# A change to a kernel

A Trainium2 kernel in raw Bass. Each change is traced through the code before it is run; then its result is given, and at the end why.

## The inputs

From the reference program:

~~~python
D_MODEL = 2048
BATCH = 1
SEQ = 256
DEPTH = 2
MLA_HEADS = 8
Q_LORA = 512
KV_LORA = 512
NOPE_DIM = 128
ROPE_DIM = 64
V_DIM = 128
ROPE_THETA = 10000.0
DIL_HEADS = 8
DIL_HEAD_DIM = 128
DIL_BRANCHES = ((128, 1), (512, 4), (2048, 16))
DIL_WIDTH = DIL_HEADS * DIL_HEAD_DIM
BLK = 128
IN_COLS = Q_LORA + KV_LORA + ROPE_DIM + 3 * DIL_WIDTH
MIX_WIDTH = MLA_HEADS * V_DIM + DIL_WIDTH
S5_GROUP = 16
S5_GROUPS = D_MODEL // S5_GROUP
S5_STATE = 64
FFN_HIDDEN = -(-8 * D_MODEL // (3 * 256)) * 256
PLE_DIM = 256
DEEPNORM_ALPHA = (2.0 * DEPTH) ** 0.25
DEEPNORM_BETA = (8.0 * DEPTH) ** -0.25
NEG = -1e30
kernel_name = 'hybrid_mla_dilated_s5_block'
~~~

The reference program's inputs, by name, type and shape:

~~~text
x: float32 [1, 256, 2048]
p: float32 [2, 1, 256, 256]
positions: int32 [1, 256]
attn_w_in: float32 [1, 2048, 4160]
mla_q_norm: float32 [1, 512]
mla_w_q_b: float32 [1, 512, 1536]
mla_kv_norm: float32 [1, 512]
mla_w_kv_b: float32 [1, 512, 2048]
attn_w_out: float32 [1, 2048, 2048]
s5_a_re: float32 [1, 128, 64]
s5_a_im: float32 [1, 128, 64]
s5_log_dt: float32 [1, 128]
s5_b_re: float32 [1, 128, 64, 16]
s5_b_im: float32 [1, 128, 64, 16]
s5_c_re: float32 [1, 128, 16, 64]
s5_c_im: float32 [1, 128, 16, 64]
s5_d: float32 [1, 2048]
s5_w_glu: float32 [1, 2048, 4096]
ln1_g: float32 [2, 2048]
ln1_b: float32 [2, 2048]
ffn_w_in: float32 [2, 2048, 11264]
ffn_w_out: float32 [2, 5632, 2048]
ple_w: float32 [2, 256, 2048]
ple_gate_w: float32 [2, 2048, 2048]
ln2_g: float32 [2, 2048]
ln2_b: float32 [2, 2048]
~~~

## The kernel

This version passes the check below. Parts that the changes do not touch are left out, as marked.

~~~python
from contextlib import ExitStack
import numpy as np
import concourse.bass as bass
from concourse import mybir
F32 = mybir.dt.float32
F32R = mybir.dt.float32r
I32 = mybir.dt.int32
ALU = mybir.AluOpType
ACT = mybir.ActivationFunctionType
AX_X = mybir.AxisListType.X
P = 128
TOK = 256
TT = TOK // P
D = 2048
KT = D // P
WB = 512
RING = 4
LAT = 512
HEADS = 8
HD = 128
ROPE = 64
# ... lines 22 to 25 left out
LAYERS = 2
ALPHA = float((2.0 * LAYERS) ** 0.25)
MLA_SCALE = float((HD + ROPE) ** -0.5)
DIL_SCALE = float(HD ** -0.5)
SLOPES = [2.0 ** (-(h + 1)) for h in range(HEADS)]
# ... lines 31 to 34 left out
PW = 2 * GROUP
# ... lines 36 to 57 left out
def build(nc, t, out):
    KB = 1024
    base = 16512
    with ExitStack() as ctx:
        def at(name, shape, kb, dt=F32):
            return nc.alloc_sbuf_tensor_at(name, shape, dt, offset=base + int(kb * KB))
        def sem(name):
            return ctx.enter_context(nc.semaphore(name))
# ... lines 66 to 68 left out
        XH = at("x_hi", [P, KT, TOK], 48, F32R)
        XL = at("x_lo", [P, KT, TOK], 64, F32R)
        RES = at("res", [P, TT, D], 80)
        GB = at("gb", [P, 2, D], 96)
# ... lines 73 to 83 left out
        VM = at("v_mla", [P, TT, HEADS * HD], 160)
        STG = at("stage", [P, 2, TT, WB], 168)
# ... lines 86 to 89 left out
        CS = at("cos_sin", [P, 2, TT, HALF], 189)
        AT = at("angle_tmp", [P, 4, TT, HALF], 190)
# ... lines 92 to 105 left out
        CH = [at(f"chain{h}", [P, SLOTS // 2, PAIRS], 8 - 8 * h) for h in range(2)]
        U4 = at("u_by_pair", [P, 4, KT, SLOTS], 96)
        UT = at("u", [P, KT, SUB, SLOTS], 144)
        Z = at("z", [P, 8, WB], 144)
        slot_kb = [160, 164, 48, 64, 52, 68, 56, 72, 60, 76, 168, 172, 176, 180]
        TS = [at(f"s5_table{n}", [P, 4, 2, P], kb) for n, kb in enumerate(slot_kb)]
# ... lines 112 to 117 stand in the diff
        B2 = at("dil_bias_rest", [P, HEADS - 2, 3 * P], 55)
        CM = at("causal", [P, 3 * P], 195.5)
        GT = at("gated", [P, 2, TT, 256], 197)
        AB = at("a_bar", [P, KT, 2, 2, 4], 201)
        PH = at("p_hi", [P, 2, TOK], 202, F32R)
        PLO = at("p_lo", [P, 2, TOK], 204, F32R)
        BS = at("bn_stats", [P, TT, 8, 6], 206)
        MV = at("mean_var", [P, TT, 2], 206.5)
        SC = at("small", [P, 24], 206.625)
        SI = at("small_int", [P, 8], 206.75, I32)
# ... lines 128 to 133 stand in the diff
        Y = PS[:, 6:8, :]
        def head_bank(h, n):
            return PS[:, 4 + h % 4, 0:n]
        coef_dram = nc.dram_tensor("s5_coef_dram", (PAIRS, SUB * 2 * P), F32, kind="Internal").ap()
        e_dram = nc.dram_tensor("s5_e_dram", (KT, P, 4 * 2 * P), F32, kind="Internal").ap()
        c_dram = nc.dram_tensor("s5_c_dram", (KT, P, 4 * 2 * P), F32, kind="Internal").ap()
        def tile_of(row):
            return row // 2 + KT // 2 * (row % 2)
        raw_full = [sem(f"raw_full{s}") for s in range(RING)]
        hi_ready, lo_ready, w_used = sem("hi_ready"), sem("lo_ready"), sem("w_used")
        x_in = [sem(f"x_in{n}") for n in range(4)]
        bias_in = sem("bias_in")
        ident_in, p_in, p1_in, const_in, gb_in, late_in = sem("ident_in"), sem("p_in"), sem("p1_in"), sem("const_in"), sem("gb_in"), sem("late_in")
        acc_free = sem("acc_free")
        turn_done = sem("turn_done")
        turn_hi = sem("turn_hi")
        turned = sem("turned")
        staged, rotated, kpe_out, kpe_turned = sem("staged"), sem("rotated"), sem("kpe_out"), sem("kpe_turned")
        key_turned, qp_turned = sem("key_turned"), sem("qp_turned")
        v_step = sem("v_step")
        sq_sum = sem("sq_sum")
        trig = sem("trig")
        s_done, s_masked, nmax, p_exp, p_ready = sem("s_done"), sem("s_masked"), sem("nmax"), sem("p_exp"), sem("p_ready")
        p_turned, pt_ready, pv_done, mix_hi, mix_ready = sem("p_turned"), sem("pt_ready"), sem("pv_done"), sem("mix_hi"), sem("mix_ready")
# ... lines 158 to 163 stand in the diff
        e_raw = [sem("e_raw0"), sem("e_raw1")]
        e_stored, e_free, e_step = [sem("e_stored0"), sem("e_stored1")], [sem("e_free0"), sem("e_free1")], sem("e_step")
        c_raw, bt_raw, skip_in, c_stored, c_step, bt_step = sem("c_raw"), sem("bt_raw"), sem("skip_in"), sem("c_stored"), sem("c_step"), sem("bt_step")
        k_done, k_out = sem("k_done"), sem("k_out")
        gain_set, hat_dve, hat_act, u_turned, u_dve, u_act = sem("gain_set"), sem("hat_dve"), sem("hat_act"), sem("u_turned"), sem("u_dve"), sem("u_act")
        u_moved, u4_dve, u4_act, slot_zero, h_norm = sem("u_moved"), sem("u4_dve"), sem("u4_act"), sem("slot_zero"), sem("h_norm")
        ts_in = [sem(f"ts_in{n}") for n in range(14)]
        e_done, e_out, square, joined, grown, even_out = sem("e_done"), sem("e_out"), sem("square"), sem("joined"), sem("grown"), sem("even_out")
        scan = [sem("scan_low"), sem("scan_high")]
        y_done, z_act, z_hi, z_split = sem("y_done"), sem("z_act"), sem("z_hi"), sem("z_split")
        stored = sem("stored")
        TG = {}
        n = 0
        for name, count in [("x", 8), ("p0", 1), ("lat", 4), ("qk", 8),
                            ("ln10", 8), ("hid0", FA + FB), ("p1", 1), ("ln11", 8),
                            ("hid1", FA + FB)]:
            TG[name] = n
            n += count
        HG = {}
        n = 0
        for name, count in [("x", 8), ("p0", 1), ("lat", 4), ("ln10", 8), ("hid0", FA + FB), ("p1", 1), ("ln11", 8),
                            ("hid1", FA + FB)]:
            HG[name] = n
            n += count
        def quarter_normed(eng, n_):
            eng.wait_ge(ln_quarter, n_)
# ... lines 190 to 193 left out
        def _(sp):
            xv = t["x"].rearrange("(t p) n -> p t n", p=P)
            def load_x(q4):
                cols = slice(WB * q4, WB * (q4 + 1))
                sp.dma_start(RES[:, :, cols], xv[:, :, cols]).then_inc(x_in[q4], 16)
            load_x(0)
            load_x(1)
            def load(w, local, c, coef, i, width):
                if c >= RING:
                    sp.wait_ge(lo_ready, lin(c - RING + 1, coef, i))
                src = w[bass.ds(lin(local, coef, i), 1)].rearrange("a p (k n) -> (a p) k n", k=2)
                sp.dma_start(RAW[:, c % RING, :, 0:width], src).then_inc(raw_full[c % RING], 16)
# ... lines 206 to 280 left out
            for q4 in range(4):
                quarter_normed(sp, 12 + q4 + 1)
                cols = slice(WB * q4, WB * (q4 + 1))
                sp.dma_start(ov[:, :, cols], RES[:, :, cols]).then_inc(stored, 16)
            sp.wait_ge(stored, 64)
        @block.tensor
        def _(pe):
            def chunk(c, coef, i, hi, lo, kt, depth, acc, width=WB):
                pe.wait_ge(lo_ready, lin(c + 1, coef, i))
                s = c % RING
                for k in range(2):
                    for q in range(TT):
                        cols = slice(q * P, (q + 1) * P)
# ... lines 294 to 299 left out
            def chunk_by_feature(c, coef, i, hi, lo, kt, depth, acc):
                pe.wait_ge(lo_ready, lin(c + 1, coef, i))
                s = c % RING
                for k in range(2):
                    for m in range(4):
                        rows = slice(P * m, P * (m + 1))
# ... lines 306 to 315 left out
            def turn(g, src, col, coef=0, i=None):
                if g >= 2:
                    pe.wait_ge(turned, lin(g - 1, coef, i))
                for k in range(2):
                    for q in range(TT):
                        last = pe.transpose(TP[:, g % 2, k, q * P:(q + 1) * P],
                                            src[:, q, col + k * P:col + (k + 1) * P], ID[:])
                last.then_inc(turn_done, 1)
            pe.wait_ge(ident_in, 16)
            def fill(out, count):
                for _ in range(count):
                    pe.matmul(out, ID[:], ID[:], start=True, stop=True)
            fill(Y[:, 1, 0:P], 6)
            def turn_x(g):
                if g % 2 == 0:
                    pe.wait_ge(x_in[g // 2], 16)
                turn(TG["x"] + g, RES[:], 256 * g)
            turn_x(0)
            turn_x(1)
            fill(Y[:, 1, 0:P], 10)
            _, per, c0, b0 = PHASES["win"]
            for b in range(8):
                acc_ready(b0 + b)
                for j in range(per):
                    if b == 0:
                        if j < 6:
                            turn_x(j + 2)
                        elif j == 6:
# ... lines 344 to 349 stand in the diff
                        first = TG["lat"] + 2 * (b - 1) if b <= 2 else TG["qk"] + 2 * (b - 3)
                        for g in range(2):
                            turn(first + g, STG[:, (b - 1) % 2], 256 * g)
            _, _, c0, b0 = PHASES["kpe"]
            acc_ready(b0)
            pe.wait_ge(lo_ready, c0 + 1)
            w_hi, w_lo = (w[:, c0 % RING].rearrange("p k n -> p (k n)") for w in (WH, WL))
            for k in range(KT):
                o, cols = A[0:ROPE, b0 % 2, 0, 0:TOK], slice(ROPE * k, ROPE * (k + 1))
                pe.matmul(o, w_hi[:, cols], XH[:, k, :], start=(k == 0), stop=False)
                pe.matmul(o, w_lo[:, cols], XH[:, k, :], start=False, stop=False)
                last = pe.matmul(o, w_hi[:, cols], XL[:, k, :], start=False, stop=(k == KT - 1))
            last.then_inc(w_used, 1)
            def turn_kpe():
                pe.wait_ge(kpe_out, 1)
                for q in range(TT):
                    first = WB // 2 + q * P
                    last = pe.transpose(Y[:, 0, ROPE * q:ROPE * (q + 1)], STG[0:ROPE, 0, 1, first:first + P], ID[0:ROPE, 0:ROPE])
                last.then_inc(kpe_turned, 1)
            QB = PHASES["qb"]
            def turn_key():
# ... lines 371 to 373 left out
                for q in range(TT):
                    last = pe.transpose(A[:, b % 2, 0, q * P:(q + 1) * P], STG[:, 0, q, 0:P], ID[:])
# ... lines 376 to 393 left out
            def scores(h):
# ... lines 395 to 399 left out
                for q in range(TT):
                    cols = slice(0, P) if q == 0 else slice(P, 3 * P)
                    keys = slice(0, (q + 1) * P)
                    rows = slice(q * P, (q + 1) * P)
# ... lines 404 to 433 left out
            def mix_chunk(j):
# ... lines 435 to 437 left out
                chunk(c0 + j, 0, None, XH, XL, 2 * j, KT, b0 % 2)
            pe.wait_ge(turned, TG["ln10"])
# ... lines 440 to 452 left out
                mix_chunk(j)
                for s in steps:
                    attention_step(s)
            for b in range(1, 4):
                acc_ready(b0 + b)
# ... lines 458 to 463 stand in the diff
                    if b < 2:
                        pe.wait_ge(acc_free, b0 - 1 + b)
# ... lines 466 to 487 stand in the diff
                        pe.transpose(Y[:, 0, n_ * PAIRS:(n_ + 1) * PAIRS], S5[:, 8 + n_, :], ID[0:PAIRS, 0:PAIRS])
                    for n_ in range(2):
                        pe.transpose(Y[:, 1, n_ * PAIRS:(n_ + 1) * PAIRS], S5[:, 6 + n_, :], ID[0:PAIRS, 0:PAIRS])
                    pe.transpose(Y[:, 1, 2 * PAIRS:2 * PAIRS + 2 * KT], S5[0:2 * KT, 29, :],
                                 ID[0:2 * KT, 0:2 * KT]).then_inc(ab_turned, 1)
                def response(it):
# ... lines 494 to 498 left out
                    for a in range(8):
                        o = Y[32 * (a % 4):32 * (a % 4) + 32, it % 2, P * (a // 4):P * (a // 4 + 1)]
# ... lines 501 to 503 left out
                def hidden_turn(b, coef=0, i=None):
                    done = (FA + FB) * layer + b
                    pe.wait_ge(hid_ready, lin(done + 1, coef, i))
                    turn(TG[f"hid{layer}"] + b, GT[:, 1], 0, coef, i)
                for part, n_in, first in (("A", FA, 0), ("B", FB, FA)):
# ... lines 509 to 519 left out
                    for b in range(4):
                        acc_ready(b0 + b)
                        for j in range(per):
                            if b == 0 and j == per - 1:
                                pe.wait_ge(turned, TG[f"hid{layer}"] + first + n_in)
                            elif b == 0 and j == 0:
                                pe.wait_ge(turned, TG[f"hid{layer}"] + first + n_in - 1)
# ... lines 527 to 535 left out
            pe.wait_ge(turned, TG["p1"])
# ... lines 537 to 547 left out
            for h in range(2):
                pe.wait_ge(u_dve, 4 * (h + 1))
                pe.wait_ge(u_act, 4 * (h + 1))
                for s in range(SUB):
                    for a in range(4):
                        rows = slice(PW * a, PW * (a + 1))
# ... lines 554 to 576 left out
            for row in range(KT):
                for lag in range(SUB):
                    for a in range(4):
                        rows = slice(PW * a, PW * (a + 1))
# ... lines 581 to 594 left out
            def first_chunk(j):
# ... lines 596 to 599 left out
                chunk(c0 + j, 0, None, XH, XL, 2 * j, KT, b0 % 2)
# ... lines 601 to 607 left out
            turn(TG["p1"], PK[:], 0)
            def glu(k, i):
# ... lines 610 to 612 left out
                for j in range(per):
                    chunk(c0 + per * k + j, 2 * per, i, XH, XL, 2 * j, KT, (b0 + k) % 2)
            blocks(pe, 8, glu)
            feed_forward(1)
        @block.scalar
        def _(act):
            act.dma_start(ID[:], t["ident"]).then_inc(ident_in, 16)
            for dst, name in [(CM[:], "causal"), (PI[:], "pos")]:
                act.dma_start(dst, t[name]).then_inc(const_in, 16)
            act.dma_start(B0[:], t["dil_bias"][:, 0:2]).then_inc(const_in, 16)
# ... lines 623 to 628 stand in the diff
                act.wait_ge(raw_full[s], lin(16 * (c // RING + 1), 16 * coef // RING, i))
                if c >= RING:
                    act.wait_ge(w_used, lin(c - RING + 1, coef, i))
                act.activation(WH[:, s, :, 0:width], RAW[:, s, :, 0:width], ACT.Copy).then_inc(hi_ready, 1)
            def hi_turned(g, dst, coef=0, i=None):
                act.wait_ge(turn_done, lin(g + 1, coef, i))
                act.activation(dst, TP[:, g % 2], ACT.Copy).then_inc(turn_hi, 1)
# ... lines 636 to 639 left out
            def stage(m, name, b, parity):
                end(name, b)
                if m >= 2:
                    pass
                act.activation(STG[:, m % 2], A[:, parity], ACT.Copy).then_inc(staged, 1)
            def win_end(b):
# ... lines 646 to 652 stand in the diff
                        act.activation(GTf[:, WB * q:WB * (q + 1)], A[:, b % 2, q], ACT.Square,
                                       accum_out=SC[:, 2 * b + q:2 * b + q + 1]).then_inc(sq_sum, 1)
                elif b < 6:
                    act.wait_ge(turn_done, TG["lat"] + 2 * (b - 1))
                    act.activation(STG[:, b % 2], A[:, b % 2], ACT.Copy).then_inc(staged, 1)
                else:
                    act.activation(VD[:, :, (b - 6) * WB:(b - 5) * WB], A[:, b % 2], ACT.Copy).then_inc(acc_free, 1)
            for b in range(8):
                for j in range(8):
                    if b == 0:
                        hi_turned(TG["x"] + j, XH[:, 2 * j:2 * j + 2, :])
                    hi(8 * b + j)
                    if b == 0 and j == 7:
                        hi_turned(TG["p0"], PH[:])
                    if j == 4 and b:
                        win_end(b - 1)
                    if b == 3 and j == 6:
                        act.wait_ge(trig, 1)
                        act.activation(CS[:, 1], AT[:, 0], ACT.Sin).then_inc(trig, 1)
                        act.activation(CS[:, 0], AT[:, 0], ACT.Sin, scale=0.5).then_inc(trig, 1)
                    if b >= 1 and j == 7 and b <= 2:
                        for g in range(2):
                            n_ = 2 * (b - 1) + g
                            hi_turned(TG["lat"] + n_, LH[:, 2 * n_:2 * n_ + 2, :])
# ... lines 677 to 680 left out
            def up_end(b):
# ... lines 682 to 684 left out
                if b == 2:
                    act.wait_ge(key_turned, 1)
                    dst, src = STG[:, 0], A[:, block_ % 2]
                elif b < 5:
                    first = 4 * (b % 3)
                    dst = (QN if b < 2 else KN)[:, first:first + 4, :].rearrange("p h n -> p (h n)")
                    src = A[:, block_ % 2].rearrange("p t n -> p (t n)")
                else:
                    dst, src = VM[:, :, (b - 5) * WB:(b - 4) * WB], A[:, block_ % 2]
                act.activation(dst, src, ACT.Copy).then_inc(acc_free, 1)
# ... lines 695 to 700 left out
            def exps(h):
# ... lines 702 to 704 left out
                scale = DIL_SCALE if h < HEADS else MLA_SCALE
                for q in range(TT):
                    cols = slice(0, P) if q == 0 else slice(P, 3 * P)
                    act.activation(PR[:, h % 2, cols], SM[:, h % 2, cols], ACT.Exp, bias=MX[:, h % 2, q:q + 1],
                                   scale=scale, accum_out=MX[:, h % 2, 2 + q:3 + q]).then_inc(p_exp, 1)
# ... lines 710 to 714 left out
            def mix_high(h):
                act.wait_ge(pv_done, h + 1)
                act.activation(XH[:, h, :], head_bank(h, TOK), ACT.Copy).then_inc(mix_hi, 1)
            for s in range(2 * HEADS + 3):
# ... lines 719 to 724 left out
                if s < 2 * HEADS:
                    exps(s)
                    hi(QB[2] + 7 + s)
            for c in range(c0 + 9, c0 + 32):
                hi(c)
            def norm_part(n_):
                act.wait_ge(ln_scalars, n_ + 1)
                for q4 in range(1, 4):
                    part = RES[:, 1, WB * q4:WB * (q4 + 1)]
                    act.activation(part, part, ACT.Identity, bias=SC[:, 23:24], scale=SC[:, 17:18]).then_inc(ln_act, 1)
            def feed_forward(layer):
                _, _, c0, b0 = PHASES[f"ple{layer}"]
# ... lines 737 to 752 stand in the diff
                    n_ = 4 * layer + b
                    if n_:
                        act.wait_ge(acc_free, PHASES[f"gate{layer}"][3] + b)
                    act.activation(GT[:, :, :, :].rearrange("p a t n -> p t a n"),
                                   A[:, (PHASES[f"gate{layer}"][3] + b) % 2].rearrange("p t (a n) -> p t a n", a=2),
                                   ACT.Sigmoid).then_inc(gate_act, 1)
                for b in range(1, 4):
                    for j in range(8):
                        hi(g0 + 8 * b + j)
# ... lines 762 to 771 left out
                def hidden_hi(b, coef=0, i=None):
                    k = b if b < FA else b - FA
                    hi_turned(TG[f"hid{layer}"] + b, HH[:, bass.ds(lin(2 * k, 2 * coef, i), 2), :], coef, i)
# ... lines 775 to 801 left out
            act.wait_ge(ln_scalars, 2)
            for n_ in (0, 2, 1, 3):
                part = RES[:, 1, WB * n_:WB * (n_ + 1)]
                act.activation(part, part, ACT.Identity, bias=SC[:, 23:24], scale=SC[:, 17:18]).then_inc(hat_act, 1)
            act.wait_ge(gain_set, 1)
            for b in (1, 3, 5, 7):
                act.wait_ge(u_turned, b + 1)
                for k in range(2):
                    f = tile_of(2 * b + k)
                    act.activation(UT[:, 2 * b + k].rearrange("p s n -> p (s n)"), PS[:, b, TOK * k:TOK * (k + 1)], ACT.Identity,
                                   bias=GC[:, 1, f:f + 1], scale=GC[:, 0, f:f + 1]).then_inc(u_act, 1)
# ... lines 813 to 835 left out
            def z_high(b):
# ... lines 837 to 839 left out
                act.activation(XH[:, 2 * b:2 * b + 2, :].rearrange("p k n -> p (k n)"), Z[:, b, :], ACT.Copy).then_inc(z_hi, 1)
# ... lines 841 to 869 left out
        def _(dve):
            step = [0]
            def link(ins):
                ins.then_inc(v_step, 1)
                step[0] += 1
                dve.wait_ge(v_step, step[0])
            def lo(c, coef=0, i=None, width=WB):
                s = c % RING
                dve.wait_ge(hi_ready, lin(c + 1, coef, i))
                if c >= RING:
                    dve.wait_ge(w_used, lin(c - RING + 1, coef, i))
                dve.tensor_tensor(WL[:, s, :, 0:width], RAW[:, s, :, 0:width], WH[:, s, :, 0:width].bitcast(F32),
                                  ALU.subtract).then_inc(lo_ready, 1)
            hg = [0]
            def lo_turned(g, n_hi, hi_ap, lo_ap, coef=0, i=None):
                dve.wait_ge(turn_hi, lin(n_hi + 1, coef, i))
                dve.tensor_tensor(lo_ap, TP[:, g % 2], hi_ap.bitcast(F32), ALU.subtract).then_inc(turned, 1)
            def whole_turned(g, dst, src=None):
                dve.wait_ge(turn_done, g + 1)
                dve.tensor_copy(dst, TP[:, g % 2] if src is None else src).then_inc(turned, 1)
# ... lines 890 to 892 left out
            def rsqrt(v, y, tmp, n_):
                half = SI[:, 0:n_]
                link(dve.tensor_scalar(half, v.bitcast(I32), 1, None, ALU.logical_shift_right))
                link(dve.tensor_scalar(y.bitcast(I32), half, -1.0, float(0x5F3759DF), ALU.mult, ALU.add))
                for _ in range(3):
                    link(dve.scalar_tensor_tensor(tmp, y, -0.5, y, ALU.mult, ALU.mult))
# ... lines 899 to 905 stand in the diff
                c3 = float(np.round((two_pi - c1 - c2) * 2 ** 25) / 2 ** 25)
                c4 = float(np.float32(two_pi - c1 - c2 - c3))
                link(dve.tensor_copy(SC[:, 8:10], PI[:]))
                for q in range(TT):
                    link(dve.tensor_scalar(AT[:, 0, q], AT[:, 3, q], SC[:, 8 + q:9 + q], None, ALU.mult))
                r, n_ = AT[:, 0], AT[:, 1]
                link(dve.tensor_scalar(n_, r, 1.0 / two_pi, ROUND, ALU.mult, ALU.add))
                link(dve.tensor_scalar(n_, n_, -ROUND, None, ALU.add))
                for c in (c1, c2, c3, c4):
                    link(dve.scalar_tensor_tensor(r, n_, -c, r, ALU.mult, ALU.add))
                dve.tensor_scalar(r, r, float(np.float32(3.1415925)), -float(np.float32(3.1415925)), ALU.min,
                                  ALU.max).then_inc(trig, 1)
            def cosine():
                dve.wait_ge(trig, 3)
                link(dve.tensor_tensor(CS[:, 0], CS[:, 0], CS[:, 0], ALU.mult))
                link(dve.tensor_scalar(CS[:, 0], CS[:, 0], -2.0, 1.0, ALU.mult, ALU.add))
            def rotate(src, dst, heads, half):
                first, second, op = [(0, 1, ALU.subtract), (1, 0, ALU.add)][half]
                cos = CS[:, 0].unsqueeze(2).broadcast_to([P, TT, heads, HALF])
                sin = CS[:, 1].unsqueeze(2).broadcast_to([P, TT, heads, HALF])
                tmp = GTf[:, 512:512 + TT * heads * HALF].rearrange("p (t h n) -> p t h n", t=TT, h=heads)
                link(dve.tensor_tensor(tmp, src[:, :, :, second], sin, ALU.mult))
                link(dve.tensor_tensor(dst[:, :, :, first], src[:, :, :, first], cos, ALU.mult))
# ... lines 929 to 971 left out
            dve.wait_ge(turn_done, TG["ln10"])
            dve.tensor_copy(STG[0:ROPE, 0, 1, WB // 2:WB], A[0:ROPE, PHASES["kpe"][3] % 2, 0, 0:TOK]).then_inc(kpe_out, 1)
# ... lines 974 to 1000 left out
            def mask_and_max(h):
# ... lines 1002 to 1006 left out
                scale = DIL_SCALE if h < HEADS else MLA_SCALE
                bias = B0[:, h] if h < 2 else B2[:, h - 2] if h < HEADS else CM[:]
                dve.tensor_tensor(SM[:, h % 2], head_bank(h, 3 * P), bias, ALU.add).then_inc(s_masked, 1)
# ... lines 1010 to 1014 left out
                dve.tensor_scalar(MX[:, h % 2, 0:2], SC[:, 12:14], -scale, None, ALU.mult).then_inc(nmax, 1)
# ... lines 1016 to 1024 left out
            def mix_low(h):
                dve.wait_ge(mix_hi, h + 1)
                dve.tensor_tensor(XL[:, h, :], head_bank(h, TOK), XH[:, h, :].bitcast(F32), ALU.subtract).then_inc(mix_ready, 1)
# ... lines 1028 to 1040 left out
            def add_stats(b, q, width, n_):
                return dve.bn_stats(BS[:, q, n_, :], RES[:, q, width * b:width * (b + 1)])
            def wout_end(b):
                end("wout", b)
                cols = slice(WB * b, WB * (b + 1))
                dve.scalar_tensor_tensor(RES[:, :, cols], RES[:, :, cols], ALPHA, A[:, (PHASES["wout"][3] + b) % 2],
                                         ALU.mult, ALU.add).then_inc(acc_free, 1)
                dve.wait_ge(acc_free, PHASES["wout"][3] + b + 1)
                for q in range(TT):
                    last = add_stats(b, q, WB, b)
                last.then_inc(v_step, 1)
                step[0] += 1
            for b in range(4):
                for j in range(8):
                    if 8 * b + j >= 10:
                        lo(c0 + 8 * b + j)
                    if b and j == 4:
                        wout_end(b - 1)
            def norm_scalars(n_):
                dve.wait_ge(v_step, step[0])
                for q in range(TT):
                    last = dve.bn_aggr(MV[:, q, :], BS[:, q, 0:n_, :].rearrange("p a b -> p (a b)"))
                link(last)
                link(dve.tensor_scalar(SC[:, 18:20], MV[:, :, 1], 1e-5, None, ALU.add))
                rsqrt(SC[:, 18:20], SC[:, 16:18], SC[:, 20:22], 2)
                dve.scalar_tensor_tensor(SC[:, 22:24], MV[:, :, 0], -1.0, SC[:, 16:18], ALU.mult, ALU.mult).then_inc(ln_scalars, 1)
# ... lines 1067 to 1085 stand in the diff
                ln1, ln2 = 2 * layer, 2 * layer + 1
# ... lines 1087 to 1109 stand in the diff
                    dve.scalar_tensor_tensor(RES[:, :, cols], RES[:, :, cols], ALPHA, PL[:, :, cols], ALU.mult,
                                             ALU.add).then_inc(acc_free, 1)
# ... lines 1112 to 1117 stand in the diff
                    part, k = ("A", b) if b < FA else ("B", b - FA)
                    bb = PHASES[f"in{part}{layer}"][3] + k
                    done = (FA + FB) * layer + b
                    dve.wait_ge(silu_done, lin(done + 1, coef, i))
                    dve.wait_ge(turn_done, lin(TG[f"hid{layer}"] + b, coef, i))
                    dve.tensor_tensor(GT[:, 1], A[:, bb % 2, :, 256:512], GT[:, 0],
# ... lines 1124 to 1129 left out
                def hidden_lo(b, coef=0, i=None):
                    k = b if b < FA else b - FA
                    rows = bass.ds(lin(2 * k, 2 * coef, i), 2)
                    lo_turned(TG[f"hid{layer}"] + b, HG[f"hid{layer}"] + b, HH[:, rows, :],
                              HL[:, rows, :], coef, i)
                def out_end(part, b, stats):
                    bb = PHASES[f"out{part}{layer}"][3] + b
                    end(f"out{part}{layer}", b)
                    cols = slice(WB * b, WB * (b + 1))
                    dve.tensor_tensor(RES[:, :, cols], A[:, bb % 2], RES[:, :, cols], ALU.add).then_inc(acc_free, 1)
                    if stats:
                        dve.wait_ge(acc_free, bb + 1)
                        for q in range(TT):
# ... lines 1143 to 1145 left out
                def transition():
# ... lines 1147 to 1151 left out
                    dve.tensor_copy(GC[:].rearrange("p c k -> p (c k)"), Y[:, 1, 2 * PAIRS:2 * PAIRS + 2 * KT]).then_inc(gain_set, 1)
# ... lines 1153 to 1174 left out
                def input_matrix(n, j, tile, coef=0, i=None):
# ... lines 1176 to 1196 left out
                    elif j == 6:
                        dve.wait_ge(e_step, lin(6 * tile + 5, 6 * coef, i))
                        dve.tensor_tensor(er, er, cr, ALU.subtract).then_inc(e_step, 1)
# ... lines 1200 to 1205 left out
                def output_power(it, n):
# ... lines 1207 to 1209 left out
                    if n == 0:
                        dve.wait_ge(c_raw, 16 * (it + 1))
                        ins = dve.tensor_tensor(CT[:], cr, re, ALU.mult)
                    elif n == 1:
# ... lines 1214 to 1218 left out
                        ins = dve.tensor_tensor(CO[:, 0], ci, nim, ALU.mult)
                    elif n == 2:
                        ins = dve.tensor_tensor(CO[:, 0], CT[:], CO[:, 0], ALU.add)
                    elif n == 3:
                        ins = dve.tensor_tensor(CT[:], cr, nim, ALU.mult)
                    elif n == 4:
                        ins = dve.tensor_tensor(CO[:, 1], ci, nre, ALU.mult)
                    else:
                        ins = dve.tensor_tensor(CO[:, 1], CT[:], CO[:, 1], ALU.add)
                    ins.then_inc(c_step, 1)
                def response_input(it, n):
# ... lines 1230 to 1233 left out
                    if n == 0:
                        dve.wait_ge(bt_raw, 16 * (it + 1))
                        ins = dve.tensor_tensor(BX[:], BR[:, :, 0], kr, ALU.mult)
                    elif n == 1:
                        if it:
                            dve.wait_ge(k_done, it)
                        ins = dve.tensor_tensor(BT[:, :, 0], BR[:, :, 1], nki, ALU.mult)
                    elif n == 2:
                        ins = dve.tensor_tensor(BT[:, :, 0], BX[:], BT[:, :, 0], ALU.add)
                    elif n == 3:
                        ins = dve.tensor_tensor(BX[:], BR[:, :, 0], ki, ALU.mult)
                    elif n == 4:
                        ins = dve.tensor_tensor(BT[:, :, 1], BR[:, :, 1], kr, ALU.mult)
                    else:
                        ins = dve.tensor_tensor(BT[:, :, 1], BX[:], BT[:, :, 1], ALU.add)
# ... lines 1249 to 1298 left out
                for part, n_in, first in (("A", FA, 0), ("B", FB, FA)):
# ... lines 1300 to 1329 left out
                    for b in range(nb):
                        for j in range(per):
                            lo(c0 + per * b + j)
# ... lines 1333 to 1345 left out
                if nxt is not None:
                    for j in range(RING - 1):
                        lo(nxt + j)
                out_end("B", 3, True)
                norm_scalars(4)
            def start_ple(layer, chunk_range):
                for b in chunk_range:
                    lo(PHASES[f"ple{layer}"][2] + b)
# ... lines 1354 to 1360 stand in the diff
            for n_ in (0, 2, 1, 3):
                part = RES[:, 0, WB * n_:WB * (n_ + 1)]
                dve.tensor_scalar(part, part, MV[:, 0, 0:1], SC[:, 16:17], ALU.subtract, ALU.mult).then_inc(hat_dve, 1)
            dve.wait_ge(gain_set, 1)
            for b in (0, 2, 4, 6):
# ... lines 1366 to 1375 left out
            lo(PHASES["glu"][2] + RING - 1)
# ... lines 1377 to 1382 left out
            dve.tensor_tensor(A2[:, :, 0, 0, :], t0, t1, ALU.subtract).then_inc(square, 1)
            dve.tensor_tensor(A2[:, :, 1, 1, :], t0, t1, ALU.subtract).then_inc(square, 1)
# ... lines 1385 to 1401 left out
            def join(row, n_):
# ... lines 1403 to 1410 left out
                else:
                    ins = dve.tensor_tensor(chain_of(row, 1), wide[row % 2][:, :, 0], slots_of(row, 2), ALU.add)
                ins.then_inc(joined, 1)
            def grow(row, n_):
# ... lines 1415 to 1422 left out
                else:
                    ins = dve.tensor_tensor(slots_of(row, 3), slots_of(row, 3), wide[row % 2][:, :, 0], ALU.add)
# ... lines 1425 to 1432 left out
            def chain_op(h, n_, k):
# ... lines 1434 to 1439 left out
                if n_ == 0:
                    ins = dve.tensor_tensor(prod.rearrange("p (r o x) -> p r o x", o=2, x=8), A2[:, 8 * h:8 * h + 8].rearrange("p r o c a -> p r o (c a)"),
                                            x.rearrange("p (r x) -> p r x", x=8).unsqueeze(2).broadcast_to([P, 8, 2, 8]), ALU.mult)
                elif n_ == 1:
                    pair = prod.rearrange("p (r c a) -> p r c a", c=2, a=4)
                    ins = dve.tensor_tensor(part.rearrange("p (r a) -> p r a", a=4), pair[:, :, 0, :], pair[:, :, 1, :], ALU.add)
                else:
                    ins = dve.tensor_tensor(y, y, part, ALU.add)
# ... lines 1448 to 1458 left out
            def split_z(b):
# ... lines 1460 to 1462 left out
                rows = slice(2 * b, 2 * b + 2)
                dve.tensor_tensor(XL[:, rows, :].rearrange("p k n -> p (k n)"), Z[:, b, :],
                                  XH[:, rows, :].bitcast(F32).rearrange("p k n -> p (k n)"), ALU.subtract).then_inc(z_split, 1)
# ... lines 1466 to 1477 left out
            def norm_late(q4, n_, i=None):
                cols = bass.ds(lin(WB * q4, WB if i is not None else 0, i), WB)
# ... lines 1480 to 1482 left out
                if n_ == 0:
                    dve.wait_ge(gb_in, 64)
                    dve.tensor_tensor(x, x, g, ALU.mult).then_inc(h_norm, 1)
                else:
                    dve.wait_ge(h_norm, lin(q4 + 1, per, i))
                    dve.tensor_tensor(x, x, g, ALU.add).then_inc(ln_quarter, 1)
            def glu_end(b, coef=0, i=None):
                dve.wait_ge(gate_act, lin(4 + b + 1, coef, i))
                dve.wait_ge(ln_quarter, lin(4 + b // 2 + 1, coef // 2, i))
                dve.tensor_tensor(GT[:, 1], A[:, (b0 + b) % 2, :, 0:256], GT[:, 0], ALU.mult).then_inc(glu_step, 1)
                dve.wait_ge(glu_step, lin(2 * b + 1, 2 * coef, i))
                cols = RES[:, :, bass.ds(lin(256 * b, 256 * coef, i), 256)]
                dve.scalar_tensor_tensor(cols, cols, ALPHA, GT[:, 1], ALU.mult, ALU.add).then_inc(acc_free, 1)
                dve.wait_ge(acc_free, lin(b0 + b + 1, coef, i))
                for q in range(TT):
                    last = dve.bn_stats(BS[:, q, bass.ds(lin(b, coef, i), 1), :].rearrange("p a b -> p (a b)"),
                                        RES[:, q, bass.ds(lin(256 * b, 256 * coef, i), 256)])
                last.then_inc(glu_step, 1)
            def glu(k, i):
                for j in range(8):
                    if k:
                        lo(c0 + 8 * k + j, 16, i)
# ... lines 1505 to 1509 left out
                        norm_late(1, j // 6, i)
                    if k == 7 and j == 2:
                        lo_turned(TG["p1"], HG["p1"], PH[:], PLO[:])
            blocks(dve, 8, glu)
            start_ple(1, range(RING - 1))
# ... lines 1515 to 1521 stand in the diff
        @block.gpsimd
        def _(pool):
            count = [0]
            def link(ins):
                ins.then_inc(tab, 1)
                count[0] += 1
                pool.wait_ge(tab, count[0])
            def load_gb(n_):
                layer, which = n_ // 2, n_ % 2 + 1
                for k, name in enumerate((f"ln{which}_g", f"ln{which}_b")):
                    pool.dma_start(GB[:, k, :], t[name][layer:layer + 1, :].rearrange("a n -> (a n)").partition_broadcast(P)).then_inc(gb_in, 16)
# ... lines 1533 to 1544 left out
            def tt(o, a, b, op):
                link(pool.tensor_tensor(o, a, b, op))
# ... lines 1547 to 1643 left out
            def load_input(tile, n):
                for s in range(SUB):
                    src = coef_dram[4 * tile:4 * tile + 4, 2 * P * s:2 * P * (s + 1)].partition_broadcast(PW)
                    pool.dma_start(EC[n][PW * s:PW * (s + 1)].rearrange("p a c n -> p a (c n)"), src).then_inc(e_raw[n], 16)
# ... lines 1648 to 1670 left out
            pool.wait_ge(ln_quarter, 4)
# ... lines 1672 to 1711 left out
            pool.wait_ge(ln_quarter, 8)
# ... lines 1713 to 1722 left out
def kernel(**inputs):
# ... lines 1724 to 1746 left out
        for part, first, n in (("A", 0, FA), ("B", FA, FB)):
# ... lines 1748 to 1781 left out
    bias = [np.where(n > 0, (log_n - slope * dist) / DIL_SCALE, -1e30) for slope in SLOPES]
# ... lines 1783 to 1791 left out
~~~

## The check

Each version is built for the chip and then run in the instruction-level simulator with its race detector on. The run must end, and the outputs must be finite and agree with the reference within bounds. A version can fail by a data race, a semaphore race, a deadlock, NaN or inf, wrong values, a read of memory that it has not written, or a refusal by the build. The simulator fills memory that was never written with NaN and refuses most reads of bytes that still belong to an earlier tile.

## Change 1, to the kernel above

~~~diff
--- before.py
+++ after.py
@@ -112,6 +112,8 @@
         A2 = at("a_bar_2", [P, KT, 2, 2, 4], 192.5)
         SW = at("scan_work", [P, 2, 3, PAIRS], 193.5)
         GC = at("gain_cols", [P, 2, KT], 207)
+        G1 = at("ln1_cols", [P, LAYERS, 2, KT], 207.125)
+        G1R = at("ln1_rows", [2 * LAYERS * KT, P], 201)
         PK = at("p_tok", [P, TT, PLE], 160)
         ID = at("ident", [P, P], 192)
         B0 = at("dil_bias_first", [P, 2, 3 * P], 192.5)
@@ -128,6 +130,7 @@
         PI = at("positions", [P, TT], 206.875, I32)
         MX = at("row_max", [P, 2, 4], 206.9375)
         GTf = GT[:, :, :, :].rearrange("p a t n -> p (a t n)")
+        YS = GTf.rearrange("p (a k n) -> p a k n", a=2, k=2)
         PS = ctx.enter_context(nc.psum_tensor("ps", [P, 8, WB], F32))
         A = PS[:, 0:4, :].rearrange("p (a t) n -> p a t n", t=TT)
         TP = PS[:, 4:6, :].rearrange("p a (k n) -> p a k n", k=2)
@@ -158,6 +161,8 @@
         ln_quarter = sem("ln_quarter")
         ln_scalars = sem("ln_scalars")
         ln_act, ln_pool = sem("ln_act"), sem("ln_pool")
+        ln1_turned, ln1_cols = sem("ln1_turned"), sem("ln1_cols")
+        hat1_dve, hat1_act, y_hi = sem("hat1_dve"), sem("hat1_act"), sem("y_hi")
         ple_ready, gate_act, silu_done, hid_ready = sem("ple_ready"), sem("gate_act"), sem("silu_done"), sem("hid_ready")
         glu_step = sem("glu_step")
         tab, tab_ready, coef_out, ab_turned, ab_ready = sem("tab"), sem("tab_ready"), sem("coef_out"), sem("ab_turned"), sem("ab_ready")
@@ -344,6 +349,10 @@
                             pe.wait_ge(p_in, 16)
                             turn(TG["p0"], PK[:], 0)
                         pe.wait_ge(turned, TG["x"] + j + 1)
+                    if b == 1 and j == 0:
+                        pe.wait_ge(const_in, 10 * 16)
+                        n_ = 2 * LAYERS * KT
+                        pe.transpose(Y[:, 0, 0:n_], G1R[:], ID[0:n_, 0:n_]).then_inc(ln1_turned, 1)
                     chunk(c0 + per * b + j, 0, None, XH, XL, 2 * j, KT, (b0 + b) % 2)
                     if j == 3 and 1 <= b <= 6:
                         pe.wait_ge(staged, b)
@@ -458,6 +467,11 @@
                 for j in range(per):
                     chunk(c0 + per * b + j, 0, None, XH, XL, 2 * j, KT, (b0 + b) % 2)
             def feed_forward(layer):
+                g0 = TG[f"ln1{layer}"]
+                def turn_hat(j):
+                    pe.wait_ge(hat1_dve, 4 * layer + j // 2 + 1)
+                    pe.wait_ge(hat1_act, 4 * layer + j // 2 + 1)
+                    turn(g0 + j, RES[:], 256 * j)
                 _, _, c0, b0 = PHASES[f"ple{layer}"]
                 pe.wait_ge(turned, TG[f"p{layer}"] + 1)
                 for b in range(4):
@@ -466,22 +480,21 @@
                     else:
                         pe.wait_ge(ple_ready, 4 * layer + b - 1)
                     chunk(c0 + b, 0, None, PH, PLO, 0, 2, (b0 + b) % 2)
+                    if b == 2:
+                        turn_hat(0)
+                turn_hat(1)
+                turn_hat(2)
                 _, per, c0, b0 = PHASES[f"gate{layer}"]
-                g0 = TG[f"ln1{layer}"]
                 for b in range(4):
                     acc_ready(b0 + b)
                     if b < 2:
                         pe.wait_ge(ple_ready, 4 * layer + 3 + b)
                     for j in range(per):
                         if b == 0:
-                            if j % 2 == 0:
-                                quarter_normed(pe, 8 * layer + j // 2 + 1)
-                                turn(g0 + j, RES[:], 256 * j)
-                                turn(g0 + j + 1, RES[:], 256 * (j + 1))
-                            if j == 0:
-                                fill(Y[:, 1, 0:P], 18)
                             pe.wait_ge(turned, g0 + j + 1)
                         chunk(c0 + per * b + j, 0, None, XH, XL, 2 * j, KT, (b0 + b) % 2)
+                        if b == 0 and j < 5:
+                            turn_hat(j + 3)
                 if layer == 0:
                     pe.wait_ge(tab_ready, 1)
                     for n_ in range(8):
@@ -623,6 +636,9 @@
             act.dma_start(NG[:], t["norm_gain"].partition_broadcast(P)).then_inc(const_in, 16)
             for q in range(TT):
                 act.dma_start(AT[:, 3, q, :], t["inv_freq"].partition_broadcast(P)).then_inc(const_in, 16)
+            for n_ in range(2 * LAYERS):
+                src = t[("ln1_g", "ln1_b")[n_ % 2]][n_ // 2:n_ // 2 + 1, :].rearrange("a (k p) -> (a k) p", p=P)
+                act.dma_start(G1R[KT * n_:KT * (n_ + 1)], src).then_inc(const_in, 16)
             act.dma_start(PK[:], t["p"][0].rearrange("(t p) n -> p t n", p=P)).then_inc(p_in, 16)
             def hi(c, coef=0, i=None, width=WB):
                 s = c % RING
@@ -646,7 +662,7 @@
                 end("win", b)
                 if b < 2:
                     if b == 0:
-                        act.wait_ge(const_in, 6 * 16)
+                        act.wait_ge(const_in, 10 * 16)
                     else:
                         act.wait_ge(sq_sum, 2 * b)
                     for q in range(TT):
@@ -737,16 +753,42 @@
                 g0 = PHASES[f"gate{layer}"][2]
                 for b in range(4):
                     hi(c0 + b)
-                for b in range(4):
+                def ple_out(b):
                     end(f"ple{layer}", b)
                     act.activation(PL[:, :, b * WB:(b + 1) * WB], A[:, (b0 + b) % 2], ACT.Copy).then_inc(ple_ready, 1)
-                    hi(g0 + b)
-                if layer:
-                    norm_part(2)
-                for g in range(8):
-                    hi_turned(TG[f"ln1{layer}"] + g, XH[:, 2 * g:2 * g + 2, :])
-                    if g >= 1 and g < 5:
-                        hi(g0 + 3 + g)
+                def hat(q4):
+                    act.wait_ge(ln_scalars, 2 * layer + 1)
+                    part = RES[:, 1, WB * q4:WB * (q4 + 1)]
+                    act.activation(part, part, ACT.Identity, bias=SC[:, 23:24], scale=SC[:, 17:18]).then_inc(hat1_act, 1)
+                def gained(g):
+                    act.wait_ge(turn_done, TG[f"ln1{layer}"] + g + 1)
+                    if g >= 2:
+                        act.wait_ge(turned, TG[f"ln1{layer}"] + g - 1)
+                    for k in range(2):
+                        f = 2 * g + k
+                        last = act.activation(YS[:, g % 2, k], TP[:, g % 2, k], ACT.Identity,
+                                              bias=G1[:, layer, 1, f:f + 1], scale=G1[:, layer, 0, f:f + 1])
+                    last.then_inc(turn_hi, 1)
+                act.wait_ge(ln1_cols, 1)
+                ple_out(0)
+                hi(g0)
+                ple_out(1)
+                hat(0)
+                hat(1)
+                hi(g0 + 1)
+                gained(0)
+                ple_out(2)
+                gained(1)
+                hi(g0 + 2)
+                hat(2)
+                gained(2)
+                hi(g0 + 3)
+                ple_out(3)
+                hat(3)
+                for g in range(3, 8):
+                    gained(g)
+                    if g < 7:
+                        hi(g0 + g + 1)
                 def gate_sigmoid(b):
                     end(f"gate{layer}", b)
                     done = (4 + 4) * layer * 1 + b
@@ -899,7 +941,9 @@
                     link(dve.tensor_tensor(tmp, tmp, v, ALU.mult))
                     link(dve.scalar_tensor_tensor(y, tmp, 1.5, y, ALU.add, ALU.mult))
             def angles():
-                dve.wait_ge(const_in, 6 * 16)
+                dve.wait_ge(const_in, 10 * 16)
+                dve.wait_ge(ln1_turned, 1)
+                dve.tensor_copy(G1[:].rearrange("p l c k -> p (l c k)"), Y[:, 0, 0:2 * LAYERS * KT]).then_inc(ln1_cols, 1)
                 two_pi = 2 * np.pi
                 c1 = 6.28125
                 c2 = float(np.float32(np.round((two_pi - c1) * 2 ** 17) / 2 ** 17))
@@ -1067,19 +1111,19 @@
             def norm_quarter(n_, q4):
                 dve.wait_ge(gb_in, 32 * (n_ + 1))
                 cols = slice(WB * q4, WB * (q4 + 1))
-                for q in range(TT if n_ == 0 or q4 == 0 else 1):
+                for q in range(TT if q4 == 0 else 1):
                     link(dve.scalar_tensor_tensor(RES[:, q, cols], RES[:, q, cols], MV[:, q, 0:1], GB[:, 0, cols],
                                                   ALU.subtract, ALU.mult))
                     last = dve.scalar_tensor_tensor(RES[:, q, cols], RES[:, q, cols], SC[:, 16 + q:17 + q],
                                                     GB[:, 1, cols], ALU.mult, ALU.add)
-                    if q == 0 and (n_ == 0 or q4 == 0):
+                    if q == 0 and q4 == 0:
                         last.then_inc(v_step, 1)
                         step[0] += 1
-                    elif q == 1 or n_ == 0:
+                    elif q == 1:
                         last.then_inc(ln_quarter, 1)
-                if n_ and q4:
+                if q4:
                     part = RES[:, 1, cols]
-                    dve.wait_ge(ln_act, 3 * (n_ - 2) + q4)
+                    dve.wait_ge(ln_act, q4)
                     link(dve.tensor_tensor(part, part, GB[:, 0, cols], ALU.mult))
                     dve.tensor_tensor(part, part, GB[:, 1, cols], ALU.add).then_inc(ln_quarter, 1)
             def feed_forward(layer):
@@ -1087,23 +1131,37 @@
                 c_ple, b_ple = PHASES[f"ple{layer}"][2:]
                 g0, b0 = PHASES[f"gate{layer}"][2:]
                 G = TG[f"ln1{layer}"]
+                def hat(q4):
+                    part = RES[:, 0, WB * q4:WB * (q4 + 1)]
+                    dve.tensor_scalar(part, part, MV[:, 0, 0:1], SC[:, 16:17], ALU.subtract, ALU.mult).then_inc(hat1_dve, 1)
                 def split(g):
-                    lo_turned(G + g, HG[f"ln1{layer}"] + g, XH[:, 2 * g:2 * g + 2, :],
-                              XL[:, 2 * g:2 * g + 2, :])
-                norm_quarter(ln1, 0)
-                norm_quarter(ln1, 1)
-                for q4 in range(4):
-                    lo(g0 + 2 * q4)
-                    split(2 * q4)
-                    split(2 * q4 + 1)
-                    lo(g0 + 2 * q4 + 1)
-                    if q4 < 2:
-                        norm_quarter(ln1, q4 + 2)
+                    dve.wait_ge(turn_hi, HG[f"ln1{layer}"] + g + 1)
+                    rows = slice(2 * g, 2 * g + 2)
+                    dve.tensor_copy(XH[:, rows, :], YS[:, g % 2]).then_inc(y_hi, 1)
+                    dve.wait_ge(y_hi, 8 * layer + g + 1)
+                    dve.tensor_tensor(XL[:, rows, :], YS[:, g % 2], XH[:, rows, :].bitcast(F32), ALU.subtract).then_inc(turned, 1)
+                def norm_later(q4):
+                    cols = slice(WB * q4, WB * (q4 + 1))
+                    x = RES[:, :, cols]
+                    gain, shift = (GB[:, k, cols].unsqueeze(1).broadcast_to([P, TT, WB]) for k in range(2))
+                    dve.wait_ge(gb_in, 32 * (ln1 + 1))
+                    link(dve.tensor_tensor(x, x, gain, ALU.mult))
+                    dve.tensor_tensor(x, x, shift, ALU.add).then_inc(ln_quarter, 1)
+                dve.wait_ge(ln_scalars, ln1 + 1)
+                hat(0)
+                lo(c_ple + RING - 1)
+                hat(1)
+                for g in range(8):
+                    lo(g0 + g)
+                    split(g)
+                    if g < 2:
+                        hat(g + 2)
                 def gate_end(b):
                     cols = slice(WB * b, WB * (b + 1))
                     n_ = 4 * layer + b + 1 + (8 if layer else 0)
                     dve.wait_ge(gate_act, n_)
                     dve.wait_ge(ple_ready, 4 * layer + 4)
+                    dve.wait_ge(ln_quarter, 8 * layer + b + 1)
                     g = GT[:, :, :, :].rearrange("p a t n -> p t a n")
                     pl = PL[:, :, cols].rearrange("p t (a n) -> p t a n", a=2)
                     link(dve.tensor_tensor(pl, pl, g, ALU.mult))
@@ -1112,6 +1170,8 @@
                 for b in range(1, 4):
                     for j in range(8):
                         lo(g0 + 8 * b + j)
+                        if b < 3 and j in (1, 6):
+                            norm_later(2 * (b - 1) + j // 6)
                         if j == 4:
                             gate_end(b - 1)
                 def hidden(b, coef=0, i=None):
@@ -1354,7 +1414,6 @@
             start_ple(0, range(RING - 1))
             wout_end(3)
             norm_scalars(4)
-            start_ple(0, range(RING - 1, RING))
             feed_forward(0)
             dve.memset(U4[:, :, :, 0:1], 0.0).then_inc(slot_zero, 1)
             dve.wait_ge(ln_scalars, 2)
@@ -1515,7 +1574,6 @@
             glu_end(7)
             dve.wait_ge(glu_step, 16)
             norm_scalars(8)
-            start_ple(1, range(RING - 1, RING))
             feed_forward(1)
             for q4 in range(4):
                 norm_quarter(3, q4)
~~~

### Trace

1. Inventory, in diff order.
 - Buffers: `G1` at 207.125 KB and `G1R` [64, 128] at 201 KB. `YS` is a [2, 2, 256] view of `GTf`.
 - New semaphores: `ln1_turned`, `ln1_cols`, `hat1_dve`, `hat1_act`, `y_hi`.
 - PE, win: at `b == 1 and j == 0` a transpose of `G1R` into `Y[:, 0, 0:64]`, bank 6.
 - PE, feed_forward: `turn_hat(j)` replaces the turns behind `quarter_normed`. Jobs 0 to 2 sit in and after the ple blocks, and 3 to 7 follow gate chunks 0 to 4. The `fill` is gone.
 - ACT: four more DMAs on `const_in`. Its wait goes from 96 to 160.
 - ACT, feed_forward: `ple_out`, `hat` on token half 1, and `gained` reading `TP` into `YS`. `norm_part(2)` is gone.
 - DVE: `angles` waits 160 and `ln1_turned`, then copies to `G1`. `norm_quarter` now serves only the last norm.
 - DVE, feed_forward: `hat`, a `split` that rounds `YS` into `XH` and `XL`, `norm_later`, and one more wait in `gate_end`. The last `start_ple` calls become `lo(c_ple + RING - 1)`.

2. Space. `GC` holds 2*16*4 = 128 bytes from 207 KB, so it ends at 207.125. `G1` holds 2*2*16*4 = 256 bytes and ends at 207.375 KB. In bytes, 16512 + 212352 = 228864, and the partition has 229376, so it fits. `G1R` takes 512 bytes at 201 KB, just past `GT` (197 + 4). It shares bytes with `AB`, whose printed name belongs to the later S5 part; its writer is left out.

3. Does `const_in` reach 160? `CM`, `PI`, `B0`, `NG` and two `AT` rows make 6 DMAs, and four `G1R` loads make 10. 10*16 = 160 closes the count. Rows 16n hold gain 0, shift 0, gain 1, shift 1, which is the `(l c k)` order of `G1`. The transpose takes [64, 128] with a 64 by 64 identity and gives [128, 64] in fp32, which is legal. Bank 6 is read by DVE after `ln1_turned`.

4. Can `angles` hang on `ln1_turned`? PE reaches the transpose after chunks 0 to 7, so DVE must have issued `lo(7)` first. The place of the call is left out. ACT needs `trig` only at b = 3, j = 6, so room exists, but nothing printed settles it.

5. Ring order in layer 0. ACT issues `hi` for c0 to c0+3, g0 to g0+3, then g0+4 to g0+7 in the g = 3 to 6 trips; the count and order match the old code. DVE does `lo(c_ple + 3)`, then `lo(g0 + g)` for 0 to 7, then 8 onward. No chunk is skipped.

6. Is there a cycle at the start? PE chunk c0+2 needs `ple_ready` 1, which `ple_out(0)` gives. `turn_hat(0)` needs one hat from each engine: DVE issues it first, and ACT issues it after `ple_out(1)`. `turn_hat(2)` needs `turned` at G+1, from `split(0)`, which needs `gained(0)`; ACT issues that before `gained(2)`. Middle trip: `gained(4)` needs `turn_hat(4)` after chunk g0+1, which needs `split(1)`, already possible. Last: `gained(7)` needs `turn_hat(7)` after chunk g0+4, whose `hi(g0 + 4)` precedes it. No cycle appears.

7. Which bank does each job use? PE calls `turn(g0 + j, RES[:], 256 * j)`, and `turn` writes `TP[:, g % 2, k, ...]` with the global number. ACT waits `turn_done, TG[f"ln1{layer}"] + g + 1`, but reads `TP[:, g % 2, k]` with local g from 0 to 7. These agree only if TG["ln1x"] is even. The table adds x 8, p0 1, lat 4, qk 8, so p0 = 8, lat = 9, qk = 13 and ln10 = 21. That is odd.

8. Layer 0 by hand. `turn_hat(0)` is job 21 and writes `TP[:, 1]`, bank 5. `gained(0)` waits `turn_done` >= 22 and reads `TP[:, 0]`, bank 4, which still holds attention results. Job 22, `turn_hat(1)`, writes bank 4. The old path, `hi_turned(TG[...] + g, ...)`, used the global parity.

9. Does anything order `gained(0)`'s read of bank 4 with `turn_hat(1)`'s write there? After `turn_hat(0)`, PE waits `ple_ready` >= 2 for chunk c0+3, and `ple_out(1)` precedes `gained(0)` on ACT. It needs `lo_ready` for c0+3, which DVE gives between `hat(0)` and `hat(1)`. `turn_hat(1)` waits hats >= 1, already met, and in `turn` it waits `turned` >= 21, which was met before the ple blocks. None of these depends on `gained(0)`. On the other side, `gained(0)` waits only for job 21. So an ACT read and a PE write of the same bytes of bank 4 are unordered. The Trainium skill's PSUM page also says two engines on one bank and quadrant at once raise a collision.

10. Is it a single case? `gained(1)` waits `turn_done` >= 23 and reads bank 5, and job 23 writes bank 5 once `turned` >= 22. That comes from `split(0)`, which follows `gained(0)` and not `gained(1)`, so this pair is unordered too. The pattern repeats up to job 28, since `gained(g)` reads the bank that `turn_hat(g + 1)` writes, and that job waits only for `split(g - 1)`. The last, `gained(7)`, reads bank 5, which holds job 27, not 28.

11. Layer 1. FFN_HIDDEN is 22*256 = 5632, so 22 hidden jobs of 256 columns fit the table if FA + FB = 22; those two definitions are left out. Then hid0 = 29, p1 = 51 and ln11 = 52, an even number, and the parities agree.

12. Remaining places. `YS` slot reuse: `gained(g)` waits `turned` at G+g-1, given by `split(g - 2)`, which closes it. `gate_sigmoid(0)` overwrites `GT` only after gate block 0, whose chunk 7 waited `turned` at G+8, so all splits are done. `norm_later` on quarter 0 writes `RES` after `split(7)`, which follows every transpose and, through `turn_hat`, every ACT hat. For b = 1, j = 1 and 6 give quarters 0 and 1; b = 2 gives 2 and 3. `gate_end(0)` at b = 1, j = 4 needs quarter count 1, already issued, and `gate_end(1)` and `gate_end(2)` are likewise supplied.

13. Weighing. The bank mismatch is certain in layer 0: every `gained` reads the wrong half of `TP`. Its values would be wrong, but the first thing met is the unordered pair on bank 4 between `gained(0)` and `turn_hat(1)`, with the bank 5 pair right behind it. A race detector should stop there before any output is compared. Wrong values is the second candidate, and a hang in the left-out `angles` placement a distant third. The forecast is a data race.

Verdict before the run: it fails with a data race (chance of passing: 3 in 100).

### Result

The version failed with a data race.

~~~text
PsumBankConflict: PSUM bank conflict (core 0): Activation READ(ps) and the earlier PE WRITE(ps) both use PSUM bank 4, partitions 0-31, and nothing orders them: the earlier instruction is PE instruction #1761 and engine Activation is only synchronized with PE instructions through #1745.
Prior Instruction I-2954 :  PE Matmult out=[dt.float32@ps_set+2432:[[4096, 128], [1, 128]]] in=[dt.float32@ident_117_set:[[128, 128], [1, 128]], dt.float32@res_54_set+2432:[[4096, 128], [1, 128]]] start_tensor_calc=True stop_tensor_calc=True is_transpose=True tile_size=(128, 128) tile_position=(0, 0)  update:S[turn_done]++1
Current Instruction I-10598 : ACT Activation wait:S[turn_done]>=22 out=[dt.float32@gated_121_set:[[1024, 128], [1, 256]]] in=[dt.float32@ps_set+2048:[[4096, 128], [1, 256]], dt.float32@ln1_cols_114_set+16:[[64, 128], [1, 1]], dt.float32@ln1_cols_114_set:[[64, 128], [1, 1]], 0] func=ActivationFunctionType.Identity 
~~~

## Trying a fix

Steps 7 to 9 found it. The message pairs PE #1761, `turn_hat(1)`'s write at `ps`+2048 in bank 4, with the read at +2048 by `gained(0)`, which waits `turn_done` >= 22 only. That count covers job 21 in bank 5. A repair must make `gained` follow the global job parity; `YS` may keep local slots.

~~~diff
--- before.py
+++ after.py
@@ -767,5 +767,5 @@
                     for k in range(2):
                         f = 2 * g + k
-                        last = act.activation(YS[:, g % 2, k], TP[:, g % 2, k], ACT.Identity,
+                        last = act.activation(YS[:, g % 2, k], TP[:, (TG[f"ln1{layer}"] + g) % 2, k], ACT.Identity,
                                               bias=G1[:, layer, 1, f:f + 1], scale=G1[:, layer, 0, f:f + 1])
                     last.then_inc(turn_hi, 1)
~~~

Job 21 + g and its reader now use the same bank, and the next write there waits for `turned` from `split(g)`, which follows `gained(g)` through `turn_hi`. Layer 1 keeps its banks if its base is even. No count changes. The remaining risk is what this race hid: a left-out reader of the moved buffers, or the values. The early transpose and `angles` rest on left-out lines, but the printed waits close, so a pass is likely. Chance of passing: 85 in 100.

The patched version passed the check.

The patched line makes layer 0 read the right banks, and the check found no further fault behind the race; nothing was run on a chip. The patch cures the fault, adds no wait and gives up no part of the change. The cause misplaces one end, "`turn_hat(1)`'s write at `ps`+2048": the write is at `ps_set+2432`, and only the read starts at 2048. The early transpose and `angles` rested on left-out lines.

## Why change 1 failed

The rule is in `turn`: it picks the half of `TP` by the global job number, so every reader has to take the half that this number's parity gives. Before the change `hi_turned` and `lo_turned` received that number, which kept both ends on one bank. The order between engines came from the same match: job g + 2 reuses the bank of job g only after `turned` has counted job g's split.

A chip would be harmed too (not run). The code makes every read by `gained` in layer 0 take the wrong bank, and the PSUM page describes a collision error with corrupted reads if the accesses overlap.

The trace in hindsight. Step 7 decided it by setting global job parity against local `g`; steps 8 and 9 name the two jobs that the message pairs. The reported transpose is the job's last, with k = 1, and writes other columns of bank 4 than the read takes; the same job's k = 0 transposes write the bytes read, as step 9 says. The words in step 8 that bank 4 "still holds attention results" hold only if the read comes before `turn_hat(1)`; in the run the job's write is the earlier instruction.

One phrase in step 10 is too narrow: "that job waits only for `split(g - 1)`". `turn_hat` also waits for hats, for instance `hat1_act` 4 before `turn_hat(6)`, and jobs from `turn_hat(3)` on also follow gate chunks. None of these follows `gained(g)`, so its finding stands.

The second candidate, wrong values in layer 0, is absent from the patched version. Its pass also settles for the simulator the open doubt in step 4 about `ln1_turned`, and the left-out `AB` writer in step 2. Step 11 took FA + FB = 22 from the hidden size, since those definitions are left out.

To carry over. When a new reader of a double-buffered PSUM slot replaces a helper that took the global job number, compute the first job's parity in each layer and compare writer and reader indices, because a local index agrees only where that base is even.
